# A change to a kernel

A Trainium2 kernel in Tile. Each change is traced through the code before it is run; then its result is given, and at the end why.

## The inputs

From the reference program:

~~~python
D_MODEL = 1024
BATCH = 1
SEQ = 128
DEPTH = 1
DEC_BATCH = 1
DEC_SEQ = 512
PAST_LEN = 256
GRID_W = 64
POS_BASE = 10000.0
EPS = 1e-6
HG_HEADS = 4
HG_DK = 128
HG_DV = 128
HG_WIDTH = HG_HEADS * HG_DV
HG_CHUNK = 16
SG_GROUPS = 4
SG_WIDTH = 512
SG_GROUP_DIM = SG_WIDTH // SG_GROUPS
SG_CHUNK = 128
POOL_WINDOWS = (2, 4, 8, 16)
POOL_WIDTH = 512
POOL_GROUP_DIM = POOL_WIDTH // len(POOL_WINDOWS)
N_BRANCH = 3
IN_COLS = 5 * HG_WIDTH + 2 * SG_WIDTH + POOL_WIDTH + N_BRANCH * D_MODEL
D_FF = 2816
CONV_WIDTH = 3
N_MOD = 6
kernel_name = "hybrid_hgrn2_sgmlp_pool_diffusion_step"
_drawn_inputs = setup_inputs
def setup_inputs(seed: int = 0) -> dict:
    key = jax.random.key(seed)
    ks = jax.random.split(key, 32)
    f32 = jnp.float32
    nrm = lambda k, shape, s: jax.random.normal(k, shape, f32) * s
    D = D_MODEL
    return {
        'x_prompt': nrm(ks[0], (BATCH, SEQ, D), 1.0),
        'x_sample': nrm(ks[1], (DEC_BATCH, DEC_SEQ, D), 1.0),
        'c': nrm(ks[2], (DEC_BATCH, D), 1.0),
        'state_hgrn': nrm(ks[3], (DEC_BATCH, DEPTH, 2, HG_HEADS, HG_DK, HG_DV), 0.5),
        'c_ctx': nrm(ks[4], (D,), 1.0),
        'norm_mix': 1.0 + nrm(ks[5], (DEPTH, D), 0.05),
        'norm_ffn': 1.0 + nrm(ks[6], (DEPTH, D), 0.05),
        'w_ada': nrm(ks[7], (DEPTH, D, N_MOD * D), 0.5 * D ** -0.5),
        'b_ada': nrm(ks[8], (DEPTH, N_MOD * D), 0.02),
        'w_in': nrm(ks[9], (DEPTH, D, IN_COLS), D ** -0.5),
        'lb_logits': nrm(ks[10], (DEPTH, 2, HG_WIDTH), 0.5),
        'hg_norm': 1.0 + nrm(ks[11], (DEPTH, HG_DV), 0.05),
        'w_branch_hg': nrm(ks[12], (DEPTH, HG_WIDTH, D), HG_WIDTH ** -0.5),
        'w_branch_sg': nrm(ks[13], (DEPTH, SG_WIDTH, D), SG_WIDTH ** -0.5),
        'w_branch_pool': nrm(ks[14], (DEPTH, POOL_WIDTH, D), POOL_WIDTH ** -0.5),
        'w_out': nrm(ks[15], (DEPTH, D, D), D ** -0.5),
        'sg_norm': 1.0 + nrm(ks[16], (DEPTH, SG_WIDTH), 0.05),
        'sg_w': nrm(ks[17], (DEPTH, SG_GROUPS, SG_CHUNK, SG_CHUNK), SG_CHUNK ** -0.5),
        'sg_b': 1.0 + nrm(ks[18], (DEPTH, SG_GROUPS, SG_CHUNK), 0.1),
        'pool_w': nrm(ks[19], (DEPTH, len(POOL_WINDOWS), POOL_GROUP_DIM, POOL_GROUP_DIM), POOL_GROUP_DIM ** -0.5),
        'pool_scale': 1.0 + nrm(ks[20], (DEPTH, POOL_WIDTH), 0.1),
        'ffn_up': nrm(ks[21], (DEPTH, D, 2 * D_FF), D ** -0.5),
        'ffn_conv_w': nrm(ks[22], (DEPTH, CONV_WIDTH, 2 * D_FF), CONV_WIDTH ** -0.5),
        'ffn_conv_b': nrm(ks[23], (DEPTH, 2 * D_FF), 0.02),
        'ffn_down': nrm(ks[24], (DEPTH, D_FF, D), D_FF ** -0.5),
        'final_norm': 1.0 + nrm(ks[25], (D,), 0.05),
    }
def setup_inputs(seed=0):
    import zlib
    import numpy as np
    out = dict(_drawn_inputs(seed))
    spreads = {}
    factors = {'state_hgrn': 25.202,
     'norm_ffn': 4.078,
     'hg_norm': 8.0,
     'sg_norm': 8.0,
     'sg_b': 5.271,
     'pool_scale': 4.014,
     'ffn_conv_b': 8.0}
    for name, (base, spread) in spreads.items():
        noise = np.random.default_rng([zlib.crc32(name.encode()), seed]).standard_normal(out[name].shape)
        drawn = base * np.exp(spread * noise) if base else spread * noise
        out[name] = __import__('jax').numpy.asarray(drawn.astype(out[name].dtype))
    for name, factor in factors.items():
        out[name] = (out[name] * factor).astype(out[name].dtype)
    return out
~~~

## The kernel

This version passes the check below. Parts that the changes do not touch are left out, as marked.

~~~python
from contextlib import ExitStack
import numpy as np
import concourse.bass as bass
import concourse.tile as tile
from concourse import mybir
from concourse._compat import with_exitstack
F32 = mybir.dt.float32
F32R = mybir.dt.float32r
I32 = mybir.dt.int32
AF = mybir.ActivationFunctionType
ALU = mybir.AluOpType
PSUM = bass.MemoryType.PSUM
P = 128
D = 1024
KD = D // P
TS, TP = 512, 128
T = TS + TP
NT = T // P
HALF = T // 2
GAP = 4
TF = T + GAP
H = TF // 2
DFF = 2816
NFF = DFF // P
HK = KD // 2
WBUFS = 9
NH = 4
# ... lines 28 to 31 left out
OFF_Q, OFF_FF, OFF_FB, OFF_ZI, OFF_ZG, OFF_ZU, OFF_ZV, OFF_ZP, OFF_GATE = (
# ... lines 33 to 48 left out
def block_kernel(ctx: ExitStack, tc, x_prompt, x_sample, state, w_ada, w_in, w_bhg, w_bsg,
                 w_bpool, w_out, ffn_up, ffn_down, final_norm, sg_b, params, sg_wT, pool_w,
                 ident_c, masks_c, coltab, rowtab, edge_c, gate_b,
# ... lines 52 to 54 left out
    def pool(stack, name, bufs=1, space=None, side="left"):
# ... lines 56 to 65 left out
    dram = ctx.enter_context(tc.tile_pool(name="dram", bufs=1, space=bass.MemoryType.DRAM))
# ... lines 67 to 69 left out
    ZA, ZB, ZW = 8, 8 + TS + 16, 8 + TS + 16 + TP + 8
# ... lines 71 to 75 left out
    psA = pool(psst, "psA", space=PSUM)
    psB = pool(psst, "psB", space=PSUM)
    xnT = mpool.tile([P, KD, T], F32, tag="m", name="xnT")
    xts = [spool.tile([P, D], F32, name=f"xt{i}") for i in range(NT)]
# ... lines 80 to 91 left out
    def rsqrt_mean(out, ss, n, eps=EPS):
        nc.gpsimd.tensor_scalar(out, ss, 1.0 / n, eps, op0=ALU.mult, op1=ALU.add)
        nc.gpsimd.tensor_tensor(out, out, negh[:, :ss.shape[-1]], op=ALU.pow)
    def split(hi, lo, src):
        nc.scalar.activation(hi, src, AF.Copy)
        nc.vector.tensor_tensor(lo, src, hi.bitcast(F32), op=ALU.subtract)
    def wraw(parts, nk, pl=None, bufs=4):
        raw = (pl or wpool).tile([P, 1024], F32, tag="raw", name="raw", bufs=bufs)
        n = sum(src.shape[-1] for _, src in parts)
# ... lines 101 to 104 left out
    def wpair(raw):
        nk, n = raw.shape[1:]
        return tuple(wpool.tile([P, 1024], F32R, tag="w", name=name, bufs=WBUFS)[:, 0:nk * n]
                     .rearrange("p (a b) -> p a b", a=nk) for name in ("wh", "wl"))
    def wsplit(raw):
        ws = wpair(raw)
        split(*ws, raw)
        return ws
# ... lines 113 to 116 left out
    def rows_unit(w, n, q):
        return (w, ((n * 512, 512),), 2 * q, 2)
    def unit_parts(u):
        w, spans, k0, nk = u
        at, parts = 0, []
        for c0, n in spans:
            parts.append((at, w[k0 * P:(k0 + nk) * P, c0:c0 + n].rearrange("(k p) c -> p k c", p=P)))
# ... lines 124 to 127 left out
    plan = ([rows_unit(w_in, OFF_ZI // 512, q) for q in range(4)]
            + [cols_unit(w_in, c + h * P) for h in range(NH) for c in (OFF_Q, OFF_FF, OFF_FB, OFF_ZG)]
            + [cols_unit(w_in, OFF_GATE + j * P) if what == "g" else cols_unit(w_bhg, j * P, NH)
               for what, j in HG_ORDER]
            + [rows_unit(w_out, n, q) for n in range(2) for q in range(4)]
            + [rows_unit(ffn_down, n, q) for n in range(2) for q in range(NFF // 2)])
    planned, fetched = iter(plan), []
    def fetch(n):
        while len(fetched) < n:
            u = next(planned, None)
            if u is None:
                return
            fetched.append((u, wsplit(wraw(unit_parts(u), u[3]))))
    def unit(u, ahead=2):
        fetch(1)
        got, ws = fetched.pop(0)
        assert got[1:] == u[1:] and got[0] is u[0]
        fetch(ahead)
        return ws
    def mm3(out, ws, xs, first, last, more=False):
        (wh, wl), (xh, xl) = ws, xs
        nc.tensor.matmul(out, lhsT=wh, rhs=xh, start=first, stop=False, skip_group_check=more)
        nc.tensor.matmul(out, lhsT=wh, rhs=xl, start=False, stop=False, skip_group_check=more)
        nc.tensor.matmul(out, lhsT=wl, rhs=xh, start=False, stop=last, skip_group_check=more)
    now, due = [0], []
    def later(n, fn):
        at = now[0] + n
        i = sum(d <= at for d, _ in due)
        due.insert(i, (at, fn))
# ... lines 157 to 163 left out
    def features(ps, ws, xs, spans, nk=KD):
        for i, (a, b) in spans:
            for k in range(nk):
                mm3(ps[:, i, 0:b - a], ws(k) if callable(ws) else tuple(w[:, k, :] for w in ws),
                    tuple(x[:, k, a:b] for x in xs), k == 0, k == nk - 1)
                if k % 2 == 1:
                    tick()
    def tokens(w, n, xs, tile_, done, ahead=True):
        ws = [unit(rows_unit(w, n, q), 0) for q in range(4)]
        for i in range(NT):
            ps = tile_()
            for k in range(KD):
                mm3(ps, tuple(t[:, k, i * P:(i + 1) * P] for t in xs), tuple(w[:, k % 2, :] for w in ws[k // 2]),
                    k == 0, k == KD - 1)
                if k == KD - 1:
                    done(i, ps)
                if k % 2 == 1:
                    if i == NT - 1 and ahead:
                        fetch(min(k // 2 + 1, 3))
                    tick()
    def load_x(i):
        nc.sync.dma_start(xts[i][:], x_sample[0, i * P:(i + 1) * P, :] if i < 4 else x_prompt[0])
    def load_zv(q):
        wzv[q] = wraw(unit_parts(rows_unit(w_in, OFF_ZV // 512, q)), 2)
    def load_mod(k):
        spans = ((k * P, P), (D + k * P, P))
        for k0 in (0, 4):
            araw.append(wraw(unit_parts((w_ada, spans, k0, 4)), 4, spool, RAWS))
# ... lines 192 to 208 left out
    def ada(raw, k0, ps, mixed=True):
# ... lines 210 to 224 left out
    def set_shift(sh, base, j, t):
        n = t.shape[1]
        nc.vector.tensor_tensor(sh[:, j:j + n, :], t, wide(par("b_ada", base * KD + j, n)), op=ALU.add)
    def set_scale(sc, base, gain, j, t):
        n = t.shape[1]
        jj = base * KD + j
        nc.vector.tensor_tensor(sc[:, j:j + n, :], t, wide(b1[:, jj:jj + n]), op=ALU.add)
        nc.vector.tensor_tensor(sc[:, j:j + n, :], sc[:, j:j + n, :], wide(par(gain, j, n)), op=ALU.mult)
    gscr = dram.tile([2, 2, D], F32, name="gscr")
    def load_gate(pl, n):
        g = pl.tile([P, 2, D], F32, tag="gbc", name="gbc", bufs=1)
        a = gscr[:]
        nc.sync.dma_start(g[:], bass.AP(a.tensor, a.offset + n * 2 * D, [[0, P], [D, 2], [1, D]]))
        return g
    xscr = dram.tile([TS, D], F32, name="xscr")
    ZS = ((0, (0, HALF)), (1, (HALF, T)))
    hx = (hpool.tile([P, KD, T], F32R, name="h1h"), hpool.tile([P, KD, T], F32R, name="h1l"))
    qscr = dram.tile([P, 2, HK, HALF], F32, name="qscr")
    vscr = dram.tile([P, NT, 512], F32, name="vscr")
    junk = spool.tile([P, D], F32, name="junk")
    def modulate1(k, between=lambda: None):
        full = xnT[:, k, :]
        if k == 0:
            nc.vector.tensor_scalar(full[:, 0:TS], xnT[:, k, 0:TS], sc1[:, k, 0:1], sh1[:, k, 0:1],
                                    op0=ALU.mult, op1=ALU.add)
        for v, a, b in ((0, 0, TS), (1, TS, T))[k == 0:]:
            nc.scalar.activation(full[:, a:b], xnT[:, k, a:b], AF.Identity,
                                 bias=sh1[:, k, v:v + 1], scale=sc1[:, k, v:v + 1])
        nc.scalar.activation(hx[0][:, k, :], full, AF.Copy)
        between()
        nc.vector.tensor_tensor(hx[1][:, k, :], full, hx[0][:, k, :].bitcast(F32), op=ALU.subtract)
    rs, xns, pts = {}, {}, {}
    def positions(i):
        nc.vector.tensor_tensor(xts[i][:, 0:512], xts[i][:, 0:512], pps[i][:], op=ALU.add)
        nc.vector.tensor_tensor(xts[i][:, 512:], xts[i][:, 512:], ctab[:], op=ALU.add)
    def factor(i):
# ... lines 261 to 263 left out
        rsqrt_mean(rs[i][:], ss[:], D)
    def scaled(i):
        xns[i] = spool.tile([P, D], F32, tag="xn", name="xn", bufs=3)
        nc.vector.tensor_scalar(xns[i][:], xts[i][:], rs[i][:], None, op0=ALU.mult)
    def transpose1(i):
        pts[i] = [psA.tile([P, 4, P], F32, tag="zv", name="pt", bufs=6) for hf in range(2)]
# ... lines 270 to 275 left out
    def conditioning():
# ... lines 277 to 280 left out
        nc.vector.tensor_scalar(b1[:], par("b_ada", 0, 48), 1.0, None, op0=ALU.add)
# ... lines 282 to 294 left out
    with tc.manual_schedule(engines={mybir.EngineType.Activation, mybir.EngineType.DVE, mybir.EngineType.Pool}):
        nc.scalar.activation(rowsr[:], rows_[:], AF.Copy)
        pps = [psA.tile([P, 512], F32, tag="zv", name="pp", bufs=6) for i in range(4)]
# ... lines 298 to 318 left out
        next(mods)
# ... lines 320 to 323 left out
        next(mods)
        transpose1(4)
        wh, wl = wpair(wzv[0])
        ws = wh, wl
        nc.scalar.activation(wh, wzv[0], AF.Copy)
        transposed1(4, (0,))
        def between():
            transposed1(4, (1,))
            nc.vector.tensor_tensor(wl, wzv[0], wh.bitcast(F32), op=ALU.subtract)
        modulate1(0, between)
        next(mods)
        next(mods)
    zv_ps = {i: psA.tile([P, 512], F32, tag="zv", name=f"zv{i}", bufs=6) for i in range(5)}
    for k in range(KD):
        if k % 2 == 0 and k:
            ws = wsplit(wzv[k // 2])
        if k + 3 < KD:
            load_mod(k + 3)
        if k % 2 == 0 and k + 2 < KD:
            load_zv(k // 2 + 1)
        if k == KD - 2:
            for i in range(4):
                nc.sync.dma_start(xscr[i * P:(i + 1) * P, :], xts[i][:])
            fetch(2)
        for i in range(NT):
            tok = slice(i * P, (i + 1) * P)
            if k:
                mm3(zv_ps[i][:], tuple(x[:, k, tok] for x in hx), tuple(w[:, k % 2, :] for w in ws), False, k == KD - 1)
            elif i == 0:
                for x, w in ((0, 0), (0, 1), (1, 0)):
                    for r in range(NT):
                        nc.tensor.matmul(zv_ps[r][:], lhsT=hx[x][:, k, r * P:(r + 1) * P], rhs=ws[w][:, k % 2, :],
                                         start=(x + w == 0), stop=False)
            if i == 1:
                next(mods, None)
                next(mods, None)
    lb = keep.tile([P, 8], F32, name="lb")
    lb1 = keep.tile([P, 8], F32, name="lb1")
    tc.keep_in_program_order(nc.vector.tensor_tensor(lbe[:], par("lb", 0, 8), par("lb", 0, 8), op=ALU.subtract))
    nc.gpsimd.memset(lbr[:], float(np.e))
    nc.gpsimd.tensor_tensor(lbe[:], lbr[:], lbe[:], op=ALU.pow)
    nc.vector.reciprocal(lbr[:], lbe[:])
    nc.vector.tensor_tensor(lbe[:], lbe[:], lbr[:], op=ALU.mult)
    nc.vector.tensor_tensor(lb[:], lbe[:], lbe[:], op=ALU.subtract)
    nc.vector.tensor_scalar(lb1[:], lb[:], -1.0, 1.0, op0=ALU.mult, op1=ALU.add)
    for i in range(NT):
        nc.scalar.activation(vsg[:, i, :], zv_ps[i][:], AF.Gelu_apprx_tanh)
        ss = small.tile([P, 1], F32, name="ss")
        nc.scalar.activation(junk[:, :512], vsg[:, i, :], AF.Square, accum_out=ss[:])
        rs = small.tile([P, 1], F32, name="rs")
        rsqrt_mean(rs[:], ss[:], 512)
        nc.vector.tensor_scalar(vsg[:, i, :], vsg[:, i, :], rs[:], None, op0=ALU.mult)
# ... lines 376 to 385 stand in the diff
    ps_q = pool(zps, "ps_q", bufs=5, space=PSUM)
    def px_tile(name="px"):
        return ps_px.tile([P, 2, 512], F32, tag="px", name=name)
    def q_tile():
        return ps_q.tile([P, 512], F32, tag="q", name="q")[:, 0:HALF]
    def halves(ap):
        return ap.rearrange("p (h c) -> p h c", h=2)
    x11, x12, x21, x22 = (xnT[:, a:a + HK, c:c + HALF] for a in (0, HK) for c in (0, HALF))
    zq1, zq2, zt3 = (tuple(zk.tile([P, HK, HALF], F32R, name=name + part) for part in "hl")
                     for name in ("zq1", "zq2", "zt3"))
    zq4 = tuple(x[:, 0:HK, HALF:] for x in hx)
    for n in range(2):
        nc.sync.dma_start(qscr[:, n], zq4[n].bitcast(F32))
    nc.vector.tensor_tensor(x11, x11, x12, op=ALU.subtract)
    split(zq1[0][:], zq1[1][:], x11)
    nc.vector.tensor_tensor(x12, x22, x12, op=ALU.subtract)
    nc.vector.scalar_tensor_tensor(x22, x11, -1.0, x22, op0=ALU.mult, op1=ALU.subtract)
    split(zq2[0][:], zq2[1][:], x22)
    split(zt3[0][:], zt3[1][:], x12)
    nc.vector.scalar_tensor_tensor(x21, x21, -1.0, x22, op0=ALU.mult, op1=ALU.subtract)
    split(*zq4, x21)
    z11, z21, z22 = (tuple(x[:, a:a + HK, c:c + HALF] for x in hx) for a, c in ((0, 0), (HK, 0), (HK, HALF)))
# ... lines 408 to 425 stand in the diff
            yield None
        raws = [wraw(unit_parts(cols_unit(w_in, c)), KD) for c in (c0, c0 + P)]
        a11, a12, a21, a22 = (half_of(r, n) for r in raws for n in range(2))
        sm = zk.tile([P, HK * P], F32, tag="s", name="s", bufs=1)[:].rearrange("p (k c) -> p k c", k=HK)
        nc.vector.tensor_tensor(sm, a21, a22, op=ALU.add)
        nc.vector.tensor_tensor(a21, a21, a11, op=ALU.add)
        f = {}
        def put(ws, *names):
            for n, name in enumerate(names):
                f[name] = tuple(half_of(w, n) for w in ws)
        put(wsplit(raws[0]), "A11", "A12")
        nc.vector.tensor_tensor(a11, a11, sm, op=ALU.add)
        nc.vector.tensor_tensor(a12, a12, a11, op=ALU.add)
        ws = wpool.tile([P, 1024], F32R, tag="w", name="ws", bufs=WBUFS)[:].rearrange("p (k c) -> p k c", k=KD)
        f["s"] = half_of(ws, 0), half_of(ws, 1)
        split(*f["s"], sm)
        put(wsplit(raws[0]), "t", "u")
        yield f
        put(wsplit(raws[1]), "w", "A22")
        yield f
    pending = []
    def z_pair(done, extra=()):
        f = made.pop()
        extra = list(extra) + [lambda: None] * 2
        def product(bank, what, xs, first=False):
            for k in range(HK):
                mm3(bank, tuple(w[:, k, :] for w in f[what]), tuple(x[:, k, :] for x in xs),
                    first and k == 0, k == HK - 1, not first)
                if k % 2 == 1:
                    tick()
        a, b = q_tile(), q_tile()
        product(a, "A11", z11, True)
# ... lines 458 to 483 stand in the diff
            done(1, g1, a)
        pending.append(rest)
    def activated(func):
        def done(n, g, a=None):
            if n == 0:
                nc.scalar.activation(g[:], g[:], func)
            else:
                nc.scalar.activation(g[:, HALF:], g[:, HALF:], func, scale=-1.0)
                nc.scalar.activation(g[:, 0:HALF], a, func, scale=-1.0)
        return done
    def spatial(g, u):
# ... lines 495 to 501 stand in the diff
        nc.vector.tensor_tensor(mixf, mixf, u[:], op=ALU.mult)
        split(osg[0][:, g, :], osg[1][:, g, :], mixf)
    forms = pair_forms()
    made = [next(forms)]
    next(forms)
    gelu = activated(AF.Gelu_apprx_tanh)
    for g0 in (0, 2):
        def gelu_done(n, u, a=None, g0=g0):
# ... lines 510 to 519 stand in the diff
    scratch_ = []
    def pooling(g, z):
        w = WINDOWS[g]
        if not scratch_:
            a = wide_scratch("pooling")
            scratch_.extend(a[:, n * ZW:(n + 1) * ZW] for n in range(4))
        zp, *ws = scratch_[g % 2], scratch_[2], scratch_[3]
        for a, b in ((0, ZA), (ZA + TS, ZB), (ZB + TP, ZW)):
            nc.vector.memset(zp[:, a:b], 0.0)
        for sign, src, a, b in z:
            nc.scalar.activation(zp[:, a + ZA:b + ZA] if b <= TS else zp[:, a + ZB - TS:b + ZB - TS], src, AF.Copy,
                                 scale=sign)
        s = zp
        lo, hi = 0, ZW
        m = 1
        while m < w:
            s2 = ws[m.bit_length() % 2]
            a, b = (1, 0) if m == 1 else (m // 2, m // 2)
            lo, hi = lo + a, hi - b
            nc.vector.tensor_tensor(s2[:, lo:hi], s[:, lo - a:hi - a], s[:, lo + b:hi + b], op=ALU.add)
            s = s2
            m *= 2
        e = w // 2
        for r, c0 in ((0, ZA), (1, ZA + TS - e)):
            step = ZB - ZA if r == 0 else ZB + TP - ZA - TS
# ... lines 545 to 555 stand in the diff
        while ada_plan and len(ada_raws) < n:
            m, k = ada_plan.pop(0)
# ... lines 558 to 564 stand in the diff
        for m in (2, 5, 3, 4):
            ps = ps_px.tile([P, 256], F32, tag="ada", name="ada")[:]
            for k in range(KD):
                fetch_ada(1)
                ada(ada_raws.pop(0), k, ps, m in (3, 4))
                fetch_ada(2)
                if k == KD - 1:
                    if m in (2, 5):
                        ada_gate(m // 3, ps)
                    elif m == 3:
                        set_shift(sh2, 3, 0, per_feature(ps, KD))
                    else:
                        set_scale(sc2, 4, "norm_ffn", 0, per_feature(ps, KD))
                if k % 2 == 1:
                    yield
    rest = ada_rest()
    def products(j, w_b, o, gates, first):
        raw = wraw(unit_parts((w_b, ((j * P, 2 * P),), 0, NH)), NH)
# ... lines 583 to 589 stand in the diff
            nc.vector.tensor_tensor(halves(m if first else g[:]), ps[:, :, 0:HALF], halves(g[:]), op=ALU.mult)
            if not first:
                nc.vector.tensor_tensor(m, m, g[:], op=ALU.add)
        return [lambda n=n: columns(n) for n in range(2)]
    sigmoid = activated(AF.Sigmoid)
    def gate_pair(extra):
        gates = []
        def done(n, g, a=None):
            gates.append(g)
# ... lines 599 to 622 stand in the diff
        nc.sync.dma_start(zq4[n].bitcast(F32), qscr[:, n])
    for f in extra:
        f()
    drain()
    zps.close()
    zst.close()
    ogst = ExitStack()
    og = pool(ogst, "og")
    oh = (og.tile([P, NH, T], F32R, name="ohgh"), og.tile([P, NH, T], F32R, name="ohgl"))
    hzst = ExitStack()
    hz = pool(hzst, "hz", side="right")
    hst = ExitStack()
    hp = pool(hst, "hp", side="right")
# ... lines 636 to 642 stand in the diff
    def mm_tile(name="mm"):
        return ps_mm.tile([P, 2, 512], F32, tag="mm", name=name)
    def aux_tile(name="aux"):
        return ps_aux.tile([P, 8, P], F32, tag="aux", name=name)
    def z_cols(c0):
        ws = unit(cols_unit(w_in, c0))
        ps = mm_tile()
        features(ps, ws, hx, ZS)
        return ps
    def flat(t):
        return t[:].rearrange("p a b -> p (a b)")
    def head_inputs(h):
        q = hz.tile([P, T], F32, tag="q", name="q", bufs=1)
        tot = hz.tile([P, 2, T], F32, tag="tot", name="tot", bufs=2)
        xk = hz.tile([P, 2, T], F32, tag="xk", name="xk", bufs=2)
        gz = hz.tile([P, T], F32, tag="gz", name="gz", bufs=2)
        def sig():
            return hz.tile([P, T], F32, tag="sig", name="sig", bufs=2)
        def forget(ps, d):
            at = slice(d * NH + h, d * NH + h + 1)
            for to, sign, bias in ((tot[:, 1 - d, :], 1.0, lb[:, at]), (xk[:, d, :], -1.0, 0.0)):
                sg = sig()
                nc.scalar.activation(halves(sg[:]), ps[:, :, 0:HALF], AF.Sigmoid, scale=sign)
                nc.scalar.activation(to, sg[:], AF.Identity, scale=lb1[:, at], bias=bias)
        def silu(ps, dst, scale):
            sg = sig()
            nc.scalar.activation(halves(sg[:]), ps[:, :, 0:HALF], AF.Sigmoid)
# ... lines 670 to 675 stand in the diff
        return q, tot, xk, gz
    def head(h, q, tot, xk, gz):
        hv = slice(h * P, (h + 1) * P)
        sf = [hp.tile([P, P], F32, tag=f"sf{c}", name=f"sf{c}") for c in range(4)]
        sb = [hp.tile([P, P], F32, tag=f"sb{c}", name=f"sb{c}") for c in range(4)]
        nc.sync.dma_start(sf[0][:], state[0, 0, 0, h])
        nc.sync.dma_start(sb[3][:], state[0, 0, 1, h])
        xq = hp.tile([P, 2, T], F32, tag="xq", name="xq")
        nc.vector.tensor_tensor(xq[:], tot[:], q[:].rearrange("p (a t) -> p a t", a=1).to_broadcast([P, 2, T]),
                                op=ALU.mult)
        kd = hp.tile([P, T], F32, tag="kd", name="kd", bufs=2)
        nc.vector.tensor_tensor(kd[:], xk[:, 0, :], xk[:, 1, :], op=ALU.add)
        def scores(ck, rhs):
            px = aux_tile("scores")
            for i in range(NT):
                nc.tensor.matmul(px[:, i, :], lhsT=ck[:, i * P:(i + 1) * P], rhs=rhs(i), start=True, stop=True)
            return px
        at = hp.tile([P, NT, P], F32, tag="at", name="at")
        yield 3
        px = scores(kd, lambda i: q[:, i * P:(i + 1) * P])
        nc.vector.tensor_tensor(at[:], px[:, 0:NT, :],
                                ident[:].rearrange("p (a t) -> p a t", a=1).to_broadcast([P, NT, P]), op=ALU.mult)
        x = T
        for n, m in enumerate(LEVELS):
            ck = hp.tile([P, T], F32, tag="kd", name="ck", bufs=2)
            nc.scalar.activation(ck[:].rearrange("p (b s m) -> p b s m", s=2, m=m), level_view(xk, 0, T, m), AF.Copy)
            kv = level_view(xk, 0, T, m)
            nc.vector.tensor_tensor(kv, kv, sibling_view(tot, x + 1, -(x + 1), x, T, m), op=ALU.mult)
            yield LEVEL_TICKS[n]
            px = scores(ck, lambda i: level_view(xq, i * P, P, m))
            qv = level_view(xq, 0, T, m)
            nc.vector.tensor_tensor(qv, qv, sibling_view(tot, 1, x - 1, x, T, m), op=ALU.mult)
            nc.vector.copy_predicated(at[:], masks[:, n:n + 1, :].to_broadcast([P, NT, P]), px[:, 0:NT, :])
            x //= 2
            t2 = hp.tile([P, T >> (n % 2)], F32, tag=f"tot{n % 2}", name="tot2")
            a = tot[:]
            ev, od = (bass.AP(a.tensor, a.offset + o, [list(a.ap[0]), [2, 2 * x]]) for o in (0, 1))
            nc.vector.tensor_tensor(t2[:, 0:2 * x], ev, od, op=ALU.mult)
            tot = t2
        yield 2
        kts = []
        for d, chunks in enumerate(((0, 1, 2, 4), (1, 2, 3, 4))):
            px = aux_tile("kt")
            for n, c in enumerate(chunks):
                nc.tensor.transpose(px[:, n, :], xk[:, d, c * P:(c + 1) * P], ident[:])
            k = hp.tile([P, 4, P], F32, tag="kt", name="kt", bufs=2)
            nc.scalar.activation(k[:], px[:, 0:4, :], AF.Copy)
            kts.append((chunks, k))
        yield 2
        for d, (chunks, k) in enumerate(kts):
# ... lines 726 to 728 left out
            if d == 0:
                for c in range(3):
                    nc.vector.scalar_tensor_tensor(sf[c + 1][:], sf[c][:], tot[:, NT + c:NT + c + 1], pu[:, c, :],
                                                   op0=ALU.mult, op1=ALU.add)
            else:
                for c in (3, 2, 1):
                    nc.vector.scalar_tensor_tensor(sb[c - 1][:], sb[c][:], tot[:, c:c + 1], pu[:, c - 1, :],
                                                   op0=ALU.mult, op1=ALU.add)
            ns = hp.tile([P, P], F32, tag="ns", name="ns", bufs=2)
            nc.scalar.activation(ns[:], pu[:, 3, :], AF.Copy)
# ... lines 739 to 766 left out
    def all_heads():
        for h in range(NH):
# ... lines 769 to 772 left out
    def step():
        n = next(steps, None)
        if n is not None:
            later(n, step)
    step()
    for h in range(NH):
        ready.append(head_inputs(h))
    gates = []
    for tag in ("tot", "xk"):
        g = hz.tile([P, 2, T], F32, tag=tag, name="hgate2", bufs=2)
        gates += [g[:, 0, :], g[:, 1, :]]
    gates += [hz.tile([P, T], F32, tag=tag, name="hgate", bufs=b)[:]
              for tag, b in (("gz", 2), ("sig", 2), ("sig", 2), ("q", 1))]
    mst = ExitStack()
    for n, (what, j) in enumerate(HG_ORDER):
# ... lines 788 to 792 left out
        if what == "g":
            ps = z_cols(OFF_GATE + j * P)
            nc.scalar.activation(halves(gates[j]), ps[:, :, 0:HALF], AF.Sigmoid)
        else:
            ps, g = mm_tile(), gates[j]
            features(ps, unit(cols_unit(w_bhg, j * P, NH)), oh, ZS, NH)
            nc.vector.tensor_tensor(halves(g), ps[:, :, 0:HALF], halves(g), op=ALU.mult)
            nc.vector.tensor_tensor(merged[:, j, :], merged[:, j, :], g, op=ALU.add)
# ... lines 801 to 812 left out
    x2 = mpool.tile([P, NT, D], F32, tag="m", name="x2")
    nc.sync.dma_start(x2[:, 0:4, :], xscr[:].rearrange("(i p) d -> p i d", p=P))
    nc.sync.dma_start(x2[:, 4, :], x_prompt[0])
    x2scr = dram.tile([P, NT, D], F32, name="x2scr")
    def quarter(pl, name):
        return tuple(pl.tile([P, HK, H], F32R, tag="bf", name=name + part, bufs=6) for part in "hl")
    b11, b21, b22 = (quarter(bp, name) for name in ("b11", "b21", "b22"))
    b12 = tuple(b12p.tile([P, HK, H], F32R, name="b12" + part) for part in "hl")
    h2 = hfp.tile([P, KD, TF], F32, tag="hf", name="h2")
    nc.vector.memset(h2[:, :, TS:TS + GAP], 0.0)
    for t in b12 + b22:
        nc.vector.memset(t[:, :, TS - H:TS - H + GAP].bitcast(F32), 0.0)
    nconv = keep.tile([P, 3 * NFF], F32, name="nconv")
    nc.vector.tensor_scalar(nconv[:], par("conv_w", 3 * NFF, 3 * NFF), -1.0, None, op0=ALU.mult)
    def residual(i, n, ps, t):
        sl = slice(n * 512, (n + 1) * 512)
        nc.vector.tensor_tensor(t, ps, gate[:, i // 4, sl], op=ALU.mult)
        nc.vector.tensor_tensor(x2[:, i, sl], x2[:, i, sl], t, op=ALU.add)
# ... lines 831 to 833 left out
    def squares(i, n, sq, r):
# ... lines 835 to 837 left out
        if n == 0:
            nc.gpsimd.tensor_scalar(fh, ss[:], 1.0 / D, EPS, op0=ALU.mult, op1=ALU.add)
            return None
        rs = small.tile([P, 1], F32, name="rs")
        rsqrt_mean(rs[:], ss[:], D, fh)
        return rs
    def project(i, n, ps):
        residual(i, n, ps, hz.tile([P, T], F32, tag="gz", name="rt", bufs=2)[:, 0:512])
        xn = hz.tile([P, 2, T], F32, tag="tot", name="xn2", bufs=2)[:].rearrange("p a b -> p (a b)")[:, 0:D]
# ... lines 847 to 852 left out
        next(steps, None)
        rs = squares(i, n, xn[:, 0:512], 0)
        next(steps, None)
# ... lines 856 to 858 left out
        next(steps, None)
# ... lines 860 to 868 left out
    def transposed(i):
# ... lines 870 to 875 left out
        for c, op in ((sc2, ALU.mult), (sh2, ALU.add)):
# ... lines 877 to 890 left out
        for (hi, lo), c, src in parts:
            nc.scalar.activation(hi[:, :, c], src, AF.Copy)
# ... lines 893 to 903 left out
    def sums(p):
        s = hz.tile([P, T], F32, tag="q", name="s", bufs=1)[:, 0:512].rearrange("p (k c) -> p k c", k=HK)
        a21, a22 = (half_of(raws[p, 1], n) for n in range(2))
        nc.vector.tensor_tensor(s, a21, a22, op=ALU.add)
        nc.vector.tensor_tensor(a21, a21, half_of(raws[p, 0], 0), op=ALU.add)
        forms[p, "sum"] = s
    def sums2(p):
        a11, a12 = (half_of(raws[p, 0], n) for n in range(2))
        nc.vector.tensor_tensor(a11, a11, forms[p, "sum"], op=ALU.add)
        nc.vector.tensor_tensor(a12, a12, a11, op=ALU.add)
    def high(p, what, src, room=None):
# ... lines 915 to 919 left out
        nc.scalar.activation(hi, src, AF.Copy)
# ... lines 921 to 924 left out
    def one_form():
        return (wpool.tile([P, 1024], F32R, tag="w", name="ws", bufs=WBUFS)[:].rearrange("p (k c) -> p k c", k=KD),)
# ... lines 927 to 929 left out
    def first_unit(p):
        raws[p, 0] = up_raw(p, 0)
        if p == 0:
            room = tuple(hz.tile([P, 2, T], F32, tag="xk", name="w2", bufs=2)[:].rearrange("p a b -> p (a b)")
                         [:, 0:D].bitcast(F32R).rearrange("p (k c) -> p k c", k=KD) for _ in range(2))
            high(p, "A1", raws[p, 0], room)
            low(p, "A1")
        else:
            hi = one_form()[0]
            nc.scalar.activation(hi, raws[p, 0], AF.Copy)
            los = [hz.tile([P, T], F32, tag="sig", name="w2", bufs=2)[:, 0:512].bitcast(F32R)
                   .rearrange("p (k c) -> p k c", k=HK) for _ in range(2)]
# ... lines 942 to 944 left out
    def product(p, what, bank, xs, first=False):
        if what[0:2] == "A1":
            hi, lo = forms[p, "A1"][0:2]
            n = int(what[2])
            ws = (half_of(hi, n), lo[n] if isinstance(lo, list) else half_of(lo, n))
        elif what == "s":
            ws = of(p, "s")
        else:
            ws = of(p, *{"t": ("tu", 0), "u": ("tu", 1), "w": ("wA", 0), "A22": ("wA", 1)}[what])
        for k in range(HK):
            mm3(bank[:, 0:H], tuple(w[:, k, :] for w in ws), tuple(x[:, k, :] for x in xs),
                first and k == 0, k == HK - 1, not first)
    def early(p, n):
        if n == 0:
            banks[p, "a"] = up_tile()
            product(p, "A10", banks[p, "a"], b11, True)
        else:
            banks[p, "b"] = up_tile()
            product(p, "A11", banks[p, "b"], b21, True)
    def evacuate(p, n, bank):
        nc.scalar.activation(evs[p][:, n, :], bank[:, 0:H], AF.Copy)
    def add_to(u, bank, ev):
        nc.vector.tensor_tensor(u, bank[:, 0:H], ev, op=ALU.add)
# ... lines 968 to 974 left out
    def conv_rest(p, s):
        w0, w2 = (conv_weight(p, s, r) for r in (0, 2))
        acc, u = accs[p, s], us[p][:, s, :]
        for w, o, x in ((w0, acc[:, 1:TF], u[:, 0:TF - 1]), (w2, acc[:, 0:TF - 1], u[:, 1:TF])):
            nc.vector.scalar_tensor_tensor(o, x, w, o, op0=ALU.mult, op1=ALU.add)
    def clear_gap(p, s):
        nc.gpsimd.memset(us[p][:, s, TS:TS + GAP], 0.0)
# ... lines 982 to 994 left out
    tokens(w_out, 0, mx, up_tile, lambda i, ps: project(i, 0, ps))
    manual = ExitStack()
    manual.enter_context(tc.manual_schedule(engines={mybir.EngineType.Activation, mybir.EngineType.DVE, mybir.EngineType.Pool}))
    tokens(w_out, 1, mx, up_tile, lambda i, ps: project(i, 1, ps), False)
# ... lines 999 to 1002 left out
    q1, q2, t3, q4 = (tuple(tp.tile([P, HK, H], F32R, name=name + part) for part in "hl")
                      for name in ("q1", "q2", "t3", "q4"))
    EARLY = 3
    SEEN = TS + GAP - H
    def plain(s, half, xs):
        bank = up_tile()
        hi, lo = forms[0, ("A1", "A2")[s]][0:2]
        for n in range(2):
            for k in range(HK):
                mm3(bank[:, 0:H], (half_of(hi, n)[:, k, :], half_of(lo, n)[:, k, :]),
                    tuple(x[:, k, :] for x in xs[n]), n + k == 0, n + k == HK)
        return lambda: nc.scalar.activation(us[0][:, s, half * H:half * H + H], bank[:, 0:H], AF.Copy)
# ... lines 1015 to 1021 left out
    next(steps)
    early(1, 0)
    next(steps)
    input_sums(2, 0, SEEN)
    early(1, 1)
    next(steps)
# ... lines 1028 to 1063 left out
    def down(i, n, k, ws, piece=None):
        t0 = at_token(i)
        for c, ps in pss[i] if piece is None else [pss[i][piece]]:
            mm3(ps, tuple(t[:, t0:t0 + P] for t in parts[n, k]), tuple(w[:, k % 2, c] for w in ws),
                k == 0, k == NFF - 1)
    for p in range(1, NFF + 1):
# ... lines 1070 to 1083 left out
        if real:
            if p >= EARLY:
                early(p, 1)
            evs[p] = hz.tile([P, 4, H], F32, tag="xk", name="ev", bufs=2)
            evacuate(p, 0, banks[p, "a"])
        conv_rest(last, 0)
        if real:
            banks[p, "c"] = up_tile()
            product(p, "s", banks[p, "c"], q1, True)
# ... lines 1093 to 1099 left out
            product(p, "t", banks[p, "a"], q2)
# ... lines 1101 to 1106 left out
        if not real:
            pss = [[(slice(0, 512), up_tile())] for i in range(NT)]
            ws = unit(rows_unit(ffn_down, 0, 0), 0)
            for k in range(2):
                for i in range(NT):
                    down(i, 0, k, ws)
        if summed:
            product(last, "A22", banks[last, "a"], q4)
# ... lines 1115 to 1124 left out
        if real:
            product(p, "u", banks[p, "c"], b22)
# ... lines 1127 to 1130 left out
        if summed:
            nc.scalar.activation(us[last][:, 1, 0:H], banks[last, "a"][:, 0:H], AF.Copy)
        if nxt:
            low(p + 1, "tu")
        if real:
            product(p, "w", banks[p, "a"], t3)
# ... lines 1137 to 1148 left out
    x2 = lp.tile([P, NT, D], F32, name="x2")
    nc.sync.dma_start(x2[:], x2scr[:])
    gate = load_gate(lp, 1)
    fn = lp.tile([P, D], F32, name="fn")
# ... lines 1153 to 1160 left out
    def write(i, rs):
# ... lines 1162 to 1164 left out
        nc.scalar.activation(h0, h0, AF.Copy, scale=rs[:])
# ... lines 1166 to 1170 left out
    for at, (n, k) in enumerate(order):
# ... lines 1172 to 1175 left out
        if k == 0:
            pss = [[(slice(0, 512), up_tile())] for i in range(NT - 1)]
            pss.append([(slice(q * 256, q * 256 + 256), up_tile()[:, 0:256]) for q in range(2)])
        if k % 2 == 0:
            ws = unit(rows_unit(ffn_down, n, k // 2))
        if n == 1 and k >= NFF - LAST:
            tail.append((k, ws))
            continue
        for i in range(NT):
            down(i, n, k, ws)
            if k == NFF - 1:
                finish0(i)
    with tc.manual_schedule(engines={mybir.EngineType.Activation, mybir.EngineType.DVE, mybir.EngineType.Pool}):
        ready = None
        for i in range(NT):
            for q, (c, ps) in enumerate(pss[i]):
                for k, ws in tail:
                    down(i, 1, k, ws, q)
# ... lines 1194 to 1196 left out
                nc.vector.tensor_tensor(x2[:, i, c], x2[:, i, c], rt, op=ALU.add)
# ... lines 1198 to 1203 left out
                if q < len(pss[i]) - 1:
                    nc.gpsimd.tensor_scalar(fh, ss[:], 1.0 / D, fh, op0=ALU.mult, op1=ALU.add)
                else:
                    ready = small.tile([P, 1], F32, name="rs")
                    rsqrt_mean(ready[:], ss[:], D, fh)
# ... lines 1209 to 1213 left out
_OUTS = [("y_prompt", (1, TP, D)), ("y_sample", (1, TS, D)), ("new_state", (1, 1, 2, NH, P, P))]
def constants():
    f = np.float32
    quarter = D // 4
    omega = (f(1.0) / (f(POS_BASE) ** (np.arange(quarter, dtype=f) / f(quarter)))).astype(f)
    ac = (np.arange(P) % GRID_W).astype(f)[:, None] * omega[None, :]
    ar = np.arange(TS // GRID_W, dtype=f)[:, None] * omega[None, :]
# ... lines 1221 to 1239 left out
def layout(i):
# ... lines 1241 to 1244 left out
    parts = {"c": feat(np.concatenate([i["c"], i["c_ctx"][None]])),
# ... lines 1246 to 1249 left out
             "lb": np.moveaxis(i["lb_logits"][0].reshape(2, NH, P), -1, 0).reshape(P, -1)}
    arrays = {n: i[n] for n in ("x_prompt", "x_sample")}
    arrays["state"] = i["state_hgrn"]
    for n, s in (("w_ada", "w_ada"), ("w_in", "w_in"), ("w_bhg", "w_branch_hg"), ("w_bsg", "w_branch_sg"),
                 ("w_bpool", "w_branch_pool"), ("w_out", "w_out"), ("ffn_up", "ffn_up"), ("ffn_down", "ffn_down")):
        arrays[n] = i[s][0]
    gate_b = i["b_ada"][0].reshape(6, 4, 1, 256)[[2, 5]]
    arrays["gate_b"] = np.broadcast_to(gate_b, (2, 4, 32, 256)).reshape(2, P, 256).transpose(1, 0, 2)
    arrays["final_norm"] = np.broadcast_to(i["final_norm"], (P, D))
    arrays["sg_b"] = np.broadcast_to(i["sg_b"][0], (P, NH, P))
    arrays["params"] = np.concatenate([parts[n] for n in PK], 1)
    arrays["sg_wT"] = i["sg_w"][0].transpose(2, 0, 1)
    arrays["pool_w"] = i["pool_w"][0].transpose(1, 0, 2)
    arrays.update(constants())
    return {n: np.ascontiguousarray(a) for n, a in arrays.items()}
def kernel(**inputs):
# ... lines 1266 to 1276 left out
    return tuple(r.results[0][f"out_{n}"] for n, _ in _OUTS)
~~~

## The check

Each version is built for the chip and then run in the instruction-level simulator with its race detector on. The run must end, and the outputs must be finite and agree with the reference within bounds. A version can fail by a data race, a semaphore race, a deadlock, NaN or inf, wrong values, a read of memory that it has not written, or a refusal by the build. The simulator fills memory that was never written with NaN and refuses most reads of bytes that still belong to an earlier tile. Tile gives a tile its slot at its first write; tiles of one tag take their slots in the order in which the code first writes them, while other ready work may be reordered; a deadlock over slots is found when the kernel is built. The race detector takes semaphore waits and drains, with what follows from them, as order. Queue order serves between TensorE's matmuls and transposes, except in the row-tile case below; on another engine it does not order a compute instruction's write after an earlier compute instruction's read, whatever the distance. It also counts as data races, when nothing orders them, two engines on one PSUM bank and 32-partition quadrant, reads included; two matmuls from different row tiles of one tiling mode into one bank and quadrant; and two Pool instructions in which different Q7 cores both read or both write the same 16 partitions, the cores being counted from each operand's start partition. A wait on an engine's compute instruction covers its earlier compute instructions. Most reads of SBUF or PSUM bytes last written under another tensor's name are refused, padding included.

## Change 1, to the kernel above

~~~diff
--- before.py
+++ after.py
@@ -376,10 +376,18 @@
     st.close()
     zk = pool(zst, "zk", side="right")
     def store_v(i, ps):
-        vt = zk.tile([P, T], F32, tag="u", name="v", bufs=4)[:, 0:512]
+        vt = zk.tile([P, T], F32, tag="u", name="v", bufs=7)[:, 0:512]
         nc.scalar.activation(vt, ps, AF.Copy)
         nc.sync.dma_start(vscr[:, i, :], vt)
-    tokens(w_in, OFF_ZI // 512, hx, lambda: psA.tile([P, 512], F32, tag="zv", name="zi", bufs=6)[:], store_v, False)
+    zi_ps = [psA.tile([P, 512], F32, tag="zv", name="zi", bufs=6) for i in range(NT)]
+    for q in range(4):
+        ws = unit(rows_unit(w_in, OFF_ZI // 512, q), min(2, 3 - q))
+        for k in (2 * q, 2 * q + 1):
+            for i in range(NT):
+                mm3(zi_ps[i][:], tuple(x[:, k, i * P:(i + 1) * P] for x in hx), tuple(w[:, k % 2, :] for w in ws),
+                    k == 0, k == KD - 1)
+    for i in range(NT):
+        store_v(i, zi_ps[i][:])
     psst.close()
     zps = ExitStack()
     ps_px = pool(zps, "ps_px", bufs=1, space=PSUM)
@@ -408,18 +416,17 @@
     merged = mpool.tile([P, KD, T], F32, tag="m", name="merged")
     sgw = zk.tile([P, NH, P], F32, tag="sgw", name="sgw", bufs=1)
     nc.sync.dma_start(sgw[:], sg_wT)
-    sgb = zk.tile([P, NH, P], F32, name="sgb")
+    sgb = zk.tile([P, NH, P], F32, tag="sgb", name="sgb", bufs=1)
     nc.sync.dma_start(sgb[:], sg_b)
     edge = zk.tile([P, 4, 2, 8], F32, name="edge")
     nc.sync.dma_start(edge[:], edge_c)
-    gb = zk.tile([P, 2, 256], F32, name="gb")
-    nc.sync.dma_start(gb[:], gate_b)
     def branch_operand(pl, name):
         return (pl.tile([P, NH, T], F32R, tag="oh", name=name + "h", bufs=1),
                 pl.tile([P, NH, T], F32R, tag="ol", name=name + "l", bufs=1))
     osg = branch_operand(zk, "osg")
     zpairs = iter([OFF_ZU, OFF_ZU + 2 * P] + [OFF_GATE + D + j * P for j in range(0, KD, 2)]
-                  + [OFF_ZP, OFF_ZP + 2 * P] + [OFF_GATE + 2 * D + j * P for j in range(0, KD, 2)])
+                  + [OFF_ZP, OFF_GATE + 2 * D, OFF_ZP + 2 * P]
+                  + [OFF_GATE + 2 * D + j * P for j in range(2, KD, 2)])
     def pair_forms():
         c0 = next(zpairs, None)
         if c0 is None:
@@ -458,26 +465,26 @@
         product(b, "A12", z21, True)
         while pending:
             pending.pop(0)()
-        g0, g1 = (zk.tile([P, T], F32, tag="u", name="z", bufs=4) for _ in range(2))
-        ev = zk.tile([P, 3 * HALF], F32, tag="ev", name="ev", bufs=2)[:].rearrange("p (n t) -> p n t", n=3)
-        nc.scalar.activation(ev[:, 0, :], a, AF.Copy)
+        g0, g1 = (zk.tile([P, T], F32, tag="u", name="z", bufs=7) for _ in range(2))
+        ev = [zk.tile([P, HALF], F32, tag="ev", name="ev", bufs=3)[:] for _ in range(3)]
+        nc.scalar.activation(ev[0], a, AF.Copy)
         c = q_tile()
         product(c, "s", zq1, True)
         forms = pair_forms()
-        nc.scalar.activation(ev[:, 1, :], c, AF.Copy)
-        nc.vector.tensor_tensor(g0[:, 0:HALF], b, ev[:, 0, :], op=ALU.add)
+        nc.scalar.activation(ev[1], c, AF.Copy)
+        nc.vector.tensor_tensor(g0[:, 0:HALF], b, ev[0], op=ALU.add)
         product(a, "t", zq2)
-        nc.scalar.activation(ev[:, 2, :], a, AF.Copy)
+        nc.scalar.activation(ev[2], a, AF.Copy)
         following = next(forms)
         extra[0]()
         product(c, "u", z22)
         if following:
             next(forms)
             made.append(following)
-        nc.vector.tensor_tensor(g0[:, HALF:], c, ev[:, 2, :], op=ALU.add)
+        nc.vector.tensor_tensor(g0[:, HALF:], c, ev[2], op=ALU.add)
+        product(a, "w", zt3)
+        nc.vector.tensor_tensor(g1[:, HALF:], a, ev[1], op=ALU.add)
         done(0, g0)
-        product(a, "w", zt3)
-        nc.vector.tensor_tensor(g1[:, HALF:], a, ev[:, 1, :], op=ALU.add)
         extra[1]()
         def rest():
             product(a, "A22", zq4)
@@ -495,7 +502,7 @@
         px = px_tile()[:].rearrange("p a (b c) -> p (a b) c", c=P)
         for i in range(NT):
             nc.tensor.matmul(px[:, i, :], lhsT=vsg[:, i, g * P:(g + 1) * P], rhs=sgw[:, g, :], start=True, stop=True)
-        mix = zk.tile([P, 3 * HALF], F32, tag="ev", name="mix", bufs=2)[:, 0:T].rearrange("p (a b) -> p a b", a=NT)
+        mix = zk.tile([P, T], F32, tag="u", name="mix", bufs=7)[:].rearrange("p (a b) -> p a b", a=NT)
         bias = sgb[:, g:g + 1, :].to_broadcast([P, NT, P])
         nc.vector.scalar_tensor_tensor(mix, px[:, 0:NT, :], par("sg_norm", g), bias, op0=ALU.mult, op1=ALU.add)
         mixf = mix.rearrange("p a b -> p (a b)")
@@ -510,10 +517,11 @@
             gelu(n, u, a)
             later(6, lambda: spatial(g0 + n, u))
         z_pair(gelu_done)
+    gb = []
     def pool_out(g, pooled):
         px = px_tile()
-        for h, (a, b) in ZS:
-            nc.tensor.matmul(px[:, h, 0:HALF], lhsT=pw[:, g, :], rhs=pooled[:, a:b], start=True, stop=True)
+        for h, to, z0, n in ((0, 0, ZA, HALF), (1, 0, ZA + HALF, TS - HALF), (1, TS - HALF, ZB, TP)):
+            nc.tensor.matmul(px[:, h, to:to + n], lhsT=pw[:, g, :], rhs=pooled[:, z0:z0 + n], start=True, stop=True)
         nc.scalar.activation(halves(opl[0][:, g, :]), px[:, :, 0:HALF], AF.Copy, scale=par("pool_scale", g))
         nc.vector.scalar_tensor_tensor(halves(opl[1][:, g, :]), px[:, :, 0:HALF], par("pool_scale", g),
                                        halves(opl[0][:, g, :].bitcast(F32)), op0=ALU.mult, op1=ALU.subtract)
@@ -545,11 +553,10 @@
             a = s
             view = bass.AP(a.tensor, a.offset + c0, [list(a.ap[0]), [step, 2], [1, e]])
             nc.vector.tensor_tensor(view, view, edge[:, g:g + 1, r, 0:e].to_broadcast([P, 2, e]), op=ALU.mult)
-        pooled = zk.tile([P, T], F32, tag="u", name="pooled", bufs=4)
-        for z0, a, b in ((ZA, 0, TS), (ZB, TS, T)):
-            nc.vector.scalar_tensor_tensor(pooled[:, a:b], s[:, z0:z0 + b - a], 1.0 / w, zp[:, z0:z0 + b - a],
+        for z0, n in ((ZA, TS), (ZB, TP)):
+            nc.vector.scalar_tensor_tensor(zp[:, z0:z0 + n], s[:, z0:z0 + n], 1.0 / w, zp[:, z0:z0 + n],
                                            op0=ALU.mult, op1=ALU.subtract)
-        later(8, lambda: pool_out(g, pooled))
+        later(8, lambda: pool_out(g, zp))
     ada_plan = [(m, k) for m in (2, 5, 3, 4) for k in range(KD)]
     ada_raws = []
     def fetch_ada(n):
@@ -558,7 +565,10 @@
             ada_raws.append(wraw(unit_parts((w_ada, ((m * D, D),), k, 1)), 1, zk, 2))
     def ada_gate(n, ps):
         g = zk.tile([P, HK * P], F32, tag="s", name="g", bufs=1)[:, 0:256]
-        nc.vector.tensor_tensor(g, ps, gb[:, n, :], op=ALU.add)
+        if n == 0:
+            gb.append(zk.tile([P, NH, P], F32, tag="sgb", name="gb", bufs=1)[:].rearrange("p (n a) b -> p n (a b)", n=2))
+            nc.sync.dma_start(gb[0], gate_b)
+        nc.vector.tensor_tensor(g, ps, gb[0][:, n, :], op=ALU.add)
         for q in range(4):
             nc.sync.dma_start(gscr[n, :, q * 256:(q + 1) * 256], g[32 * q:32 * q + 2, :])
     def ada_rest():
@@ -583,7 +593,7 @@
         both = tuple(zk.tile([P, NH, 2 * P], F32R, tag="wb", name="wb", bufs=2)[:] for _ in range(2))
         split(*both, raw)
         def columns(n):
-            next(rest)
+            next(rest, None)
             ps = px_tile()
             features(ps, tuple(x[:, :, n * P:(n + 1) * P] for x in both), o, ZS, NH)
             g, m = gates[n], merged[:, j + n, :]
@@ -599,24 +609,29 @@
             sigmoid(n, g, a)
         z_pair(done, extra)
         return gates
-    extra = ()
+    idle = [lambda: next(rest)] * 2
+    extra = idle
     for j in range(0, KD, 2):
         gates = gate_pair(extra)
         extra = products(j, w_bsg, osg, gates, True)
-    for g0 in (0, 2):
-        def pool_done(n, g, a=None, g0=g0):
+    def pool_pair(g0, extra):
+        def pool_done(n, g, a=None):
             parts = [(-1.0, a, 0, HALF)] if n else [(1.0, g[:, 0:HALF], 0, HALF)]
             parts += [((1.0, -1.0)[n], g[:, x:y], x, y) for x, y in ((HALF, TS), (TS, T))]
             pooling(g0 + n, parts)
         z_pair(pool_done, extra)
-        if extra:
-            extra = ()
-            opl = branch_operand(zk, "opl")
-            pw = zk.tile([P, NH, P], F32, tag="sgw", name="pw", bufs=1)
-            nc.sync.dma_start(pw[:], pool_w)
-    for j in range(0, KD, 2):
-        gates = gate_pair(extra)
-        extra = products(j, w_bpool, opl, gates, False)
+    pool_pair(0, extra)
+    opl = branch_operand(zk, "opl")
+    pw = zk.tile([P, NH, P], F32, tag="sgw", name="pw", bufs=1)
+    nc.sync.dma_start(pw[:], pool_w)
+    gates = {0: gate_pair(idle)}
+    pool_pair(2, idle)
+    extra = idle[:1]
+    for j in range(2, KD, 2):
+        extra += products(j - 2, w_bpool, opl, gates[j - 2], False)
+        gates[j] = gate_pair(extra[:2])
+        extra = extra[2:]
+    extra += products(KD - 2, w_bpool, opl, gates[KD - 2], False)
     while pending:
         pending.pop(0)()
     for n in range(2):
@@ -636,7 +651,6 @@
     masks = hp.tile([P, len(LEVELS), P], I32, name="masks")
     nc.sync.dma_start(masks[:], masks_c)
     v = hp.tile([P, NT, 512], F32, name="v")
-    nc.sync.dma_start(v[:], vscr[:])
     pst = ExitStack()
     ps_aux = pool(pst, "ps_aux", bufs=2, space=PSUM)
     ps_mm = pool(pst, "ps_mm", bufs=2, space=PSUM)
@@ -670,6 +684,8 @@
             nc.vector.scalar_tensor_tensor(halves(dst[:]), ps[:, :, 0:HALF], scale, halves(sg[:]),
                                            op0=ALU.mult, op1=ALU.mult)
         silu(z_cols(OFF_Q + h * P), q, float(P) ** -0.5)
+        if h == 0:
+            nc.sync.dma_start(v[:], vscr[:])
         forget(z_cols(OFF_FF + h * P), 0)
         forget(z_cols(OFF_FB + h * P), 1)
         silu(z_cols(OFF_ZG + h * P), gz, 1.0)
~~~

### Trace

1. The hunks in the diff's order.
   - Projection ZI: tag "u" goes from 4 to 7 slots. `tokens` becomes a k-outer loop over five "zv" PSUM tiles (tag of 6).
   - `sgb` gets a tag, the early `gb` load goes, and `zpairs` is reordered.
   - `z_pair`: three "ev" tiles of [P,320] replace two of [P,960]; `done(0, g0)` moves behind product "w".
   - `spatial`: `mix` moves to tag "u".
   - `pool_out` reads `zp` with three matmuls, and `pooling` writes its result over `zp`.
   - `ada_gate` loads `gb` into the "sgb" slot.
   - `next(rest, None)`, the `idle` extras, `pool_pair`, and columns one pair late over tag "wb" (2 slots).
   - The load of `v` moves into `head_inputs(0)`.

2. ZI weights. `fetch(2)` at k = 6 left q0 and q1. With ahead `min(2, 3 - q)`: q=0 pops q0 and fills to q1,q2; q=1 leaves q2,q3; q=2 leaves q3; q=3 leaves nothing. Three units are six "w" tiles of 9. No planned unit beyond ZI is taken, so the assertion in `unit` still meets OFF_Q next.

3. ZI banks. Can five new "zv" tiles lock against the five `zv_ps`? Tile 0 takes the sixth slot; tiles 1 to 4 wait for the Gelu reads of `zv_ps`, which precede in code and need nothing from ZI. Each tile is its own bank, with `k == 0` starting and `k == KD - 1` stopping it, so interleaving i clears no other group. `store_v` runs before `psst.close()`. The lost `tick()` calls matter only to queued work; no printed line queues any before `spatial`.

4. Space. "u" grows 3 × 2560 = 7680 bytes; "ev" falls from 7680 to 3840, and `gb` gives back 2048. Net growth is 1792 bytes per partition. The full total cannot be formed: the allocations of `vsg`, `wide_scratch` and `keep` are in left-out lines. This stays a small open risk.

5. Unit order against `zpairs`. Calls: two gelu pairs, four bsg gates, `pool_pair(0)`, gate j=0, `pool_pair(2)`, gates 2, 4, 6. The list gives ZU, ZU+2P, four GATE+D, ZP, GATE+2D, ZP+2P, then GATE+2D+2P and on. They match.

6. `z_pair`. `ev[0]` is last read by the g0 add, `ev[2]` by the second g0 add, `ev[1]` by the g1 add after "w". All precede the next pair's writes, so three slots serve. `g0` is complete before `done(0, g0)`. Bank `a` is read for `ev[2]` after "t" and accumulates "w" afterwards, as before.

7. Ticks of `spatial`. Each product ticks twice. `spatial(2)` queued after "w" comes due after A11, A12, A22 of gate pair 0. `spatial(3)`, queued in `rest`, comes due after s, t, u. Both precede `products(0, w_bsg, osg, ...)`, so osg is complete in program order. `mix` takes a "u" slot: u2, u3, one mix and two gates are at most five live tiles.

8. Does `opl` exist when `pool_out(0)` fires? It is queued after "w" of `pool_pair(0)`; `extra[1]` is a column with 4 ticks, then the pair returns and `opl` and `pw` are made. A11 and A12 give the other 4. It fires in the next pair. Both osg columns ran as extras of `pool_pair(0)`, so opl's "oh"/"ol" slots wait only on earlier readers.

9. Is `zp` overwritten before its matmul? `pooling(1)` runs in `rest` of gate pair 0 and `pool_out(1)` comes due 8 ticks on, with s, t, u, w of that pair. `pooling(2)`, which reuses `scratch_[0]`, runs after "w" of `pool_pair(2)`; `pooling(3)`, on `scratch_[1]`, later still. Both readers are traced before the memsets. In the other direction, the last sum `s` is always in `ws` since every window is at least 2, and the in-place op reads and writes the same elements.

10. Pool matmul indices. Bank 0 gets 320 columns from ZA=8. Bank 1 gets 192 from ZA+320=328, ending at 520 = ZA+TS, and then 128 at offset 192 from ZB=536. That is tokens 0..639. Two starts in bank 1 clear only bits, as the Trainium skill's PSUM page says; neither group accumulates, so the first one's data stays.

11. Is opl complete when the first bpool column reads it? `c0` of pair 0 is `extra[1]` of gate pair 2. `pooling(3)` is run by `rest` after A22; then s, t, u, w give exactly 8 ticks, and `later(8, ...)` comes due on the last tick of "w", one step ahead of `extra[1]()`. `pool_out(2)` comes due earlier, after A11, A12, A22 and s. The body of `tick` is left out; `d <= at` in `later` fits firing at equality, but the margin is zero. A strict comparison would trace the write of opl group 3 only inside that column. No printed line shows one.

12. Tag "wb" at j=4. `extra` is `[c1(0)]`, and `products(2, ...)` splits into two new "wb" tiles before `c1(0)` is traced. Both slots belong to products(0), whose last reader is `c1(0)`. Is that a cycle? `c1(0)` needs the old wb, opl, a px slot and gates[0][1]; none comes from the new split. ScalarE and VectorE are outside `manual_schedule` here, so the split may wait while other work goes ahead, and wb tiles are still first written in code order. The waiting raw tile plus two from `pair_forms` is three of 4. No loop closes. At j=6 and before the final extras the pattern repeats with c1(2) and c1(4).

13. Tag "u" there: at gate pair 2, gates[0] (2), the pool pair's tiles (2) and the new pair (2) are 6 of 7. At gate pair 4, gates[0][1], gates[2] (2) and the new pair are 5. `gates[n]` is looked up when a column runs, after `rest` appended element 1.

14. `rest` has 4 × 4 = 16 yields. Nexts: 2 idle, 6 bsg columns, 2 in `pool_pair(0)`, 2 and 2 idle, then idle plus c0(0) make 16. Later columns use the default None, and the last unguarded `next(rest)` is number 15. All four modulation vectors are finished.

15. `gb`. The fourth next ends m=2 in gate pair j=2, after `spatial(3)`, the last reader of `sgb`. The slot is 2048 bytes in both shapes, and (n a) b with n=2 gives [P,2,256], matching `gate_b`. The DMA precedes the add in code and Tile supplies the wait. For n=1 the same tile is read.

16. `v`. `head` needs the tuple from `head_inputs`, appended to `ready` only after head 0 returns, and the load is issued within it. The guard in `all_heads` is in left-out lines, but the tuple of head 0 cannot exist earlier. vscr was written by `store_v`.

17. Weighing: the riskiest new accesses are the read of opl by `c0(0)`, closed by eight ticks against `later(8, ...)`, and the early wb split, closed by the independence of `c1(0)`. Space is unproven but grows little. No failure follows from the printed lines; the forecast is a pass.

Verdict before the run: it passes the check (chance of passing: 80 in 100).

### Result

The version passed the check.

## Why change 1 passed

A near version read memory that it had not written, or went out of bounds:

~~~text
RuntimeError: Attempt to read data for sbuf tensor oplh_2344 (id: 280) accessed memory that's potentially conflicting with
  - osgh_1031 (line 426, id: 122)
~~~

From that version to this one (the hunks that bear on the fault; 6 others are left out):

~~~diff
--- before.py
+++ after.py
@@ -623,10 +625,12 @@
     pw = zk.tile([P, NH, P], F32, tag="sgw", name="pw", bufs=1)
     nc.sync.dma_start(pw[:], pool_w)
-    gates = gate_pair(idle)
+    gates = {0: gate_pair(idle)}
     pool_pair(2, idle)
-    extra = products(0, w_bpool, opl, gates, False)
+    extra = idle[:1]
     for j in range(2, KD, 2):
-        gates = gate_pair(extra)
-        extra = products(j, w_bpool, opl, gates, False)
+        extra += products(j - 2, w_bpool, opl, gates[j - 2], False)
+        gates[j] = gate_pair(extra[:2])
+        extra = extra[2:]
+    extra += products(KD - 2, w_bpool, opl, gates[KD - 2], False)
     while pending:
         pending.pop(0)()
~~~

The place nearest to breaking is the first pool-branch column, which reads all four groups of `opl` through `features`. Group 3 is written by `pool_out(3)`, queued with `later(8, ...)` in `pooling(3)`, which `rest` runs after A22 in gate pair 2. In the passing version `extra = idle[:1]` puts an idle call in the first position, so column 0 of products(0) becomes `extra[1]`. It runs after s, t, u and w, two ticks each, eight in all, so `pool_out(3)` is traced first.

The near version had `extra = products(0, w_bpool, opl, gates, False)`, making that column `extra[0]`, called after s and t. That is four ticks. The column adds one of its own before its k = 3 matmul, so five of the eight had passed when it read group 3. Those bytes still belonged to `osgh`, which had held the single slot of tag "oh". The message names exactly `oplh` against `osgh`. The group is inferred from the tick count, since the message gives none.

The deciding rule comes from the message and the check: most reads of bytes last written under another tensor's name are refused, this matmul's read of `opl` among them. Tile orders accesses as traced and cannot order a read behind a write that is traced later.

On a chip. No chip run of this version is shown, and a pass in the simulator leaves that open.

The trace in hindsight. The forecast was right. Step 11 decided it: it found the zero margin, "exactly 8 ticks", and named group 3 as the part at risk. The recounts agree: 1792 bytes net in step 4, eight ticks in steps 8 and 11, 16 yields with unguarded call 15 in step 14. Step 11 relied on the left-out body of `tick`, step 16 on the left-out guard of `all_heads`, and step 4 could not form the space total. The pass settles these for the build and simulator: the last tick of w fires the queued work in time, the pools fit, and the early "wb" split in step 12 does not deadlock.

To carry over. When delayed callbacks and interleaved extras are reordered, count the ticks between the queuing of each producer and the first call that reads its tile, down to the last group. A read traced before its write gets no protection from Tile, and in a reused slot it meets the earlier tile's bytes.
